# Even rounds: projection tiles 3 to 5 and two HGRN2 levels respread through the RWKV inverse and state-hop stretch of the tensor engine, with the tile-3 gate evacuated earlier

A Trainium2 kernel in raw Bass, reviewed for correctness before it was run.

## The reference

~~~python
import jax, jax.numpy as jnp
from jax import lax
import numpy as np
D_MODEL = 1024
BATCH = 1
SEQ = 512
DEPTH = 2
P_DIM = 256
N_EVEN = (DEPTH + 1) // 2
N_ODD = DEPTH // 2
EPS = 1e-6
A_HEADS = 8
A_HEAD_DIM = 128
A_WIDTH = A_HEADS * A_HEAD_DIM
A_CHUNK = 64
B_HEADS = 16
B_HEAD_DIM = 64
B_WIDTH = B_HEADS * B_HEAD_DIM
B_RANK_W = 64
B_RANK_A = 64
B_LN_EPS = 64e-5
RW_SLAB = 3 * B_WIDTH + B_RANK_W + B_RANK_A
EV_WIDTH = A_WIDTH + B_WIDTH
EV_IN = 3 * A_WIDTH + RW_SLAB + EV_WIDTH
C_HEADS = 8
C_HEAD_DIM = 64
C_WIDTH = C_HEADS * C_HEAD_DIM
C_BLOCK = 256
C_TOPK = 3
C_QCHUNK = 16
D_BLOCKS = 8
D_BLOCK_DIM = 128
D_WIDTH = D_BLOCKS * D_BLOCK_DIM
D_CONV = 4
LRU_C = 8.0
OD_WIDTH = C_WIDTH + D_WIDTH
OD_IN = 3 * C_WIDTH + D_WIDTH + OD_WIDTH
kernel_name = 'hybrid_hgrn2_rwkv7_moba_rglru_trunk'
def _rmsnorm(x, g):
    xf = x.astype(jnp.float32)
    y = xf * lax.rsqrt(jnp.mean(jnp.square(xf), axis=-1, keepdims=True) + EPS)
    return (y * g.astype(jnp.float32)).astype(x.dtype)
def _shift(z):
    return jnp.pad(z, ((0, 0), (1, 0), (0, 0)))[:, :-1]
def _hgrn2(q, f_logit, i, lb):
    bsz, seq, _ = q.shape
    log_f = jnp.logaddexp(jnp.log(lb), jnp.log1p(-lb) + jax.nn.log_sigmoid(f_logit))
    k = -jnp.expm1(log_f)
    q = jax.nn.silu(q)
    nc = seq // A_CHUNK
    def chunks(z):
        return z.reshape(bsz, nc, A_CHUNK, A_HEADS, A_HEAD_DIM).transpose(1, 0, 3, 2, 4)
    causal = jnp.tril(jnp.ones((A_CHUNK, A_CHUNK), dtype=bool))
    def step(state, inp):
        qc, gc, kc, vc = inp
        G = jnp.cumsum(gc, axis=2)
        diff = jnp.where(causal[:, :, None], G[:, :, :, None, :] - G[:, :, None, :, :], -jnp.inf)
        attn = jnp.einsum('bhtk,bhsk,bhtsk->bhts', qc, kc, jnp.exp(diff))
        o = jnp.einsum('bhts,bhsv->bhtv', attn, vc) + jnp.einsum('bhtk,bhkv->bhtv', qc * jnp.exp(G), state)
        g_last = G[:, :, -1:, :]
        state = jnp.exp(g_last[:, :, 0, :, None]) * state + jnp.einsum('bhsk,bhsv->bhkv', kc * jnp.exp(g_last - G), vc)
        return state, o
    s0 = jnp.zeros((bsz, A_HEADS, A_HEAD_DIM, A_HEAD_DIM), q.dtype)
    _, o = lax.scan(step, s0, (chunks(q), chunks(log_f), chunks(k), chunks(i)))
    return o.transpose(1, 0, 3, 2, 4).reshape(bsz, seq, A_HEADS, A_HEAD_DIM)
def _rwkv7(r, k, v, w_lr, a_lr, w0, w2, a0, a2, k_k, k_a, r_k, ln_g, ln_b):
    bsz, seq, _ = r.shape
    hs = (B_HEADS, B_HEAD_DIM)
    heads = lambda z: z.reshape(bsz, seq, B_HEADS, B_HEAD_DIM)
    w = -jax.nn.softplus(-(w0 + jnp.tanh(w_lr) @ w2)) - 0.5
    decay = jnp.exp(-jnp.exp(w))
    a = jax.nn.sigmoid(a0 + a_lr @ a2)
    r, k, v, a, decay = heads(r), heads(k), heads(v), heads(a), heads(decay)
    kk = k * k_k.reshape(hs)
    kk = kk / jnp.maximum(jnp.linalg.norm(kk, axis=-1, keepdims=True), 1e-12)
    k = k * (1.0 + (a - 1.0) * k_a.reshape(hs))
    def step(state, inp):
        rt, wt, kt, vt, kkt, at = inp
        sa = jnp.einsum('bhvk,bhk->bhv', state, -kkt)
        state = state * wt[:, :, None, :] + sa[..., None] * (kkt * at)[:, :, None, :] + vt[..., None] * kt[:, :, None, :]
        return state, jnp.einsum('bhvk,bhk->bhv', state, rt)
    tm = lambda z: jnp.moveaxis(z, 1, 0)
    s0 = jnp.zeros((bsz, B_HEADS, B_HEAD_DIM, B_HEAD_DIM), r.dtype)
    _, y = lax.scan(step, s0, (tm(r), tm(decay), tm(k), tm(v), tm(kk), tm(a)))
    y = jnp.moveaxis(y, 0, 1)
    mu = jnp.mean(y, axis=-1, keepdims=True)
    var = jnp.mean(jnp.square(y - mu), axis=-1, keepdims=True)
    y = (y - mu) * lax.rsqrt(var + B_LN_EPS) * ln_g.reshape(hs) + ln_b.reshape(hs)
    y = y + jnp.sum(r * k * r_k.reshape(hs), axis=-1, keepdims=True) * v
    return y.reshape(bsz, seq, B_WIDTH)
def _moba(q, k, v):
    bsz, seq, _ = q.shape
    nb = -(-seq // C_BLOCK)
    sp = nb * C_BLOCK
    nq = sp // C_QCHUNK
    topk = min(C_TOPK, nb)
    scale = C_HEAD_DIM ** -0.5
    def heads(z):
        z = jnp.pad(z, ((0, 0), (0, sp - seq), (0, 0)))
        return z.reshape(bsz, sp, C_HEADS, C_HEAD_DIM).transpose(0, 2, 1, 3)
    qh, kh, vh = heads(q), heads(k), heads(v)
    kb = kh.reshape(bsz, C_HEADS, nb, C_BLOCK, C_HEAD_DIM)
    vb = vh.reshape(bsz, C_HEADS, nb, C_BLOCK, C_HEAD_DIM)
    qblk = jnp.arange(sp) // C_BLOCK
    gate = jnp.einsum('bhtd,bhnd->bhtn', qh, jnp.mean(kb, axis=3)).astype(jnp.float32)
    gate = jnp.where(jnp.arange(nb)[None, :] < qblk[:, None], gate, -jnp.inf)
    _, idx = lax.top_k(gate, topk)
    valid = idx < qblk[:, None]
    to_chunks = lambda z: jnp.moveaxis(z.reshape(bsz, C_HEADS, nq, C_QCHUNK, z.shape[-1]), 2, 0)
    bi = jnp.arange(bsz)[:, None, None, None]
    hi = jnp.arange(C_HEADS)[None, :, None, None]
    key_off = jnp.arange(C_BLOCK)
    q_off = jnp.arange(C_QCHUNK)
    def attend(args):
        qc, ic, vc_, start = args
        k_sel = kb[bi, hi, ic]
        v_sel = vb[bi, hi, ic]
        blk = start // C_BLOCK
        k_own = lax.dynamic_index_in_dim(kb, blk, axis=2, keepdims=False)
        v_own = lax.dynamic_index_in_dim(vb, blk, axis=2, keepdims=False)
        s_sel = jnp.einsum('bhqd,bhqjkd->bhqjk', qc, k_sel).astype(jnp.float32) * scale
        s_sel = jnp.where(vc_[..., None], s_sel, -jnp.inf).reshape(bsz, C_HEADS, C_QCHUNK, topk * C_BLOCK)
        s_own = jnp.einsum('bhqd,bhkd->bhqk', qc, k_own).astype(jnp.float32) * scale
        causal = (blk * C_BLOCK + key_off)[None, :] <= (start + q_off)[:, None]
        s_own = jnp.where(causal, s_own, -jnp.inf)
        prob = jax.nn.softmax(jnp.concatenate([s_sel, s_own], axis=-1), axis=-1).astype(v.dtype)
        p_sel = prob[..., :topk * C_BLOCK].reshape(bsz, C_HEADS, C_QCHUNK, topk, C_BLOCK)
        p_own = prob[..., topk * C_BLOCK:]
        return jnp.einsum('bhqjk,bhqjkd->bhqd', p_sel, v_sel) + jnp.einsum('bhqk,bhkd->bhqd', p_own, v_own)
    starts = jnp.arange(nq, dtype=jnp.int32) * C_QCHUNK
    o = lax.map(attend, (to_chunks(qh), to_chunks(idx), to_chunks(valid), starts))
    o = o.transpose(1, 2, 0, 3, 4).reshape(bsz, C_HEADS, sp, C_HEAD_DIM)[:, :, :seq]
    return o.transpose(0, 2, 1, 3).reshape(bsz, seq, C_WIDTH)
def _rglru(xr, conv_w, conv_b, wa, ba, wx, bx, lam):
    bsz, seq, _ = xr.shape
    xf = xr.astype(jnp.float32)
    xc = lax.conv_general_dilated(xf, conv_w.astype(jnp.float32)[:, None, :], window_strides=(1,),
                                  padding=[(D_CONV - 1, 0)], dimension_numbers=('NWC', 'WIO', 'NWC'),
                                  feature_group_count=D_WIDTH) + conv_b
    blocks = xc.reshape(bsz, seq, D_BLOCKS, D_BLOCK_DIM)
    r = jax.nn.sigmoid(jnp.einsum('bsnd,nde->bsne', blocks, wa).reshape(bsz, seq, D_WIDTH) + ba)
    i = jax.nn.sigmoid(jnp.einsum('bsnd,nde->bsne', blocks, wx).reshape(bsz, seq, D_WIDTH) + bx)
    log_a = -LRU_C * r * jax.nn.softplus(-lam)
    a = jnp.exp(log_a)
    b = jnp.sqrt(-jnp.expm1(2.0 * log_a)) * (i * xc)
    def combine(lhs, rhs):
        return lhs[0] * rhs[0], rhs[0] * lhs[1] + rhs[1]
    _, h = lax.associative_scan(combine, (a, b), axis=1)
    return h
def _even_layer(x, norm_g, w_in, w_out, lb, hg_norm, mu, w0, w2, a0, a2, k_k, k_a, r_k, ln_g, ln_b):
    bsz, seq, _ = x.shape
    h = _rmsnorm(x, norm_g)
    z = (h @ w_in).astype(jnp.float32)
    za, zb, gate = jnp.split(z, [3 * A_WIDTH, 3 * A_WIDTH + RW_SLAB], axis=-1)
    qa, fa, ia = jnp.split(za, 3, axis=-1)
    zb = zb + (_shift(zb) - zb) * mu
    rb, kb, vb, wlr, alr = jnp.split(zb, [B_WIDTH, 2 * B_WIDTH, 3 * B_WIDTH, 3 * B_WIDTH + B_RANK_W], axis=-1)
    oa = _rmsnorm(_hgrn2(qa, fa, ia, lb), hg_norm.reshape(A_HEADS, A_HEAD_DIM)).reshape(bsz, seq, A_WIDTH)
    ob = _rwkv7(rb, kb, vb, wlr, alr, w0, w2, a0, a2, k_k, k_a, r_k, ln_g, ln_b)
    y = jnp.concatenate([oa, ob], axis=-1) * jax.nn.silu(gate)
    return y.astype(x.dtype) @ w_out
def _odd_layer(x, norm_g, w_in, w_out, conv_w, conv_b, wa, ba, wx, bx, lam):
    h = _rmsnorm(x, norm_g)
    z = h @ w_in
    qc, kc, vc, xd, gate = jnp.split(z, [C_WIDTH, 2 * C_WIDTH, 3 * C_WIDTH, 3 * C_WIDTH + D_WIDTH], axis=-1)
    oc = _moba(qc, kc, vc).astype(jnp.float32)
    od = _rglru(xd, conv_w, conv_b, wa, ba, wx, bx, lam)
    y = jnp.concatenate([oc, od], axis=-1) * jax.nn.silu(gate.astype(jnp.float32))
    return y.astype(x.dtype) @ w_out
def setup_inputs(seed: int = 0) -> dict:
    key = jax.random.key(seed)
    ks = iter(jax.random.split(key, 40))
    nrm = lambda shape, scale: scale * jax.random.normal(next(ks), shape, jnp.float32)
    gain = lambda shape: 1.0 + 0.1 * jax.random.normal(next(ks), shape, jnp.float32)
    uni = lambda shape, lo, hi: jax.random.uniform(next(ks), shape, jnp.float32, lo, hi)
    a8 = uni((N_ODD, D_WIDTH), 0.9, 0.999)
    sig = a8 ** (1.0 / LRU_C)
    lam = jnp.log(sig) - jnp.log1p(-sig)
    return {
        'x': nrm((BATCH, SEQ, D_MODEL), 1.0),
        'p': nrm((DEPTH, BATCH, SEQ, P_DIM), 1.0),
        'ev_norm': gain((N_EVEN, D_MODEL)),
        'ev_w_in': nrm((N_EVEN, D_MODEL, EV_IN), D_MODEL ** -0.5),
        'ev_w_out': nrm((N_EVEN, EV_WIDTH, D_MODEL), EV_WIDTH ** -0.5),
        'hg_lb_logits': 1.0 + nrm((N_EVEN, A_WIDTH), 0.5),
        'hg_norm': gain((N_EVEN, A_WIDTH)),
        'rw_mu': uni((N_EVEN, RW_SLAB), 0.0, 1.0),
        'rw_w0': uni((N_EVEN, B_WIDTH), -6.5, -1.5),
        'rw_w2': nrm((N_EVEN, B_RANK_W, B_WIDTH), 0.5 * B_RANK_W ** -0.5),
        'rw_a0': nrm((N_EVEN, B_WIDTH), 0.1),
        'rw_a2': nrm((N_EVEN, B_RANK_A, B_WIDTH), B_RANK_A ** -0.5),
        'rw_k_k': 0.85 + nrm((N_EVEN, B_WIDTH), 0.05),
        'rw_k_a': 1.0 + nrm((N_EVEN, B_WIDTH), 0.05),
        'rw_r_k': nrm((N_EVEN, B_WIDTH), 0.1),
        'rw_ln_g': gain((N_EVEN, B_WIDTH)),
        'rw_ln_b': nrm((N_EVEN, B_WIDTH), 0.01),
        'od_norm': gain((N_ODD, D_MODEL)),
        'od_w_in': nrm((N_ODD, D_MODEL, OD_IN), D_MODEL ** -0.5),
        'od_w_out': nrm((N_ODD, OD_WIDTH, D_MODEL), OD_WIDTH ** -0.5),
        'lru_conv_w': nrm((N_ODD, D_CONV, D_WIDTH), D_CONV ** -0.5),
        'lru_conv_b': nrm((N_ODD, D_WIDTH), 0.01),
        'lru_wa': nrm((N_ODD, D_BLOCKS, D_BLOCK_DIM, D_BLOCK_DIM), D_BLOCK_DIM ** -0.5),
        'lru_ba': nrm((N_ODD, D_WIDTH), 0.01),
        'lru_wx': nrm((N_ODD, D_BLOCKS, D_BLOCK_DIM, D_BLOCK_DIM), D_BLOCK_DIM ** -0.5),
        'lru_bx': nrm((N_ODD, D_WIDTH), 0.01),
        'lru_lambda': lam,
        'ple_proj': nrm((DEPTH, P_DIM, D_MODEL), P_DIM ** -0.5),
        'ple_gate': nrm((DEPTH, D_MODEL, D_MODEL), D_MODEL ** -0.5),
        'ple_norm': gain((DEPTH, D_MODEL)),
        'final_norm': gain((D_MODEL,)),
    }
def reference(x, p, ev_norm, ev_w_in, ev_w_out, hg_lb_logits, hg_norm, rw_mu, rw_w0, rw_w2, rw_a0, rw_a2,
              rw_k_k, rw_k_a, rw_r_k, rw_ln_g, rw_ln_b, od_norm, od_w_in, od_w_out, lru_conv_w, lru_conv_b,
              lru_wa, lru_ba, lru_wx, lru_bx, lru_lambda, ple_proj, ple_gate, ple_norm, final_norm):
    s = jax.nn.softmax(hg_lb_logits.astype(jnp.float32), axis=0)
    lower_bounds = jnp.maximum(jnp.cumsum(s, axis=0) - s[0], 0.0)
    for i in range(DEPTH):
        j = i // 2
        if i % 2 == 0:
            x = x + _even_layer(x, ev_norm[j], ev_w_in[j], ev_w_out[j], lower_bounds[j], hg_norm[j], rw_mu[j],
                                rw_w0[j], rw_w2[j], rw_a0[j], rw_a2[j], rw_k_k[j], rw_k_a[j], rw_r_k[j],
                                rw_ln_g[j], rw_ln_b[j])
        else:
            x = x + _odd_layer(x, od_norm[j], od_w_in[j], od_w_out[j], lru_conv_w[j], lru_conv_b[j],
                               lru_wa[j], lru_ba[j], lru_wx[j], lru_bx[j], lru_lambda[j])
        x = x + (p[i] @ ple_proj[i]) * jax.nn.sigmoid(_rmsnorm(x, ple_norm[i]) @ ple_gate[i])
    return _rmsnorm(x, final_norm)
_drawn_inputs = setup_inputs
def setup_inputs(seed=0):
    import zlib
    import numpy as np
    out = dict(_drawn_inputs(seed))
    spreads = {}
    factors = {'rw_w2': 8.0,
     'rw_a0': 4.62,
     'rw_k_k': 17.207,
     'rw_k_a': 3.231,
     'rw_ln_b': 8.0,
     'lru_conv_b': 3.638,
     'lru_ba': 64.0,
     'lru_bx': 64.0}
    for name, (base, spread) in spreads.items():
        noise = np.random.default_rng([zlib.crc32(name.encode()), seed]).standard_normal(out[name].shape)
        drawn = base * np.exp(spread * noise) if base else spread * noise
        out[name] = __import__('jax').numpy.asarray(drawn.astype(out[name].dtype))
    for name, factor in factors.items():
        out[name] = (out[name] * factor).astype(out[name].dtype)
    return out
~~~

## The kernel before

This version passed the check below.

Parts that the change does not touch are left out, as marked.

~~~python
from contextlib import ExitStack
import numpy as np
import concourse.bass as bass
from concourse import mybir
F32 = mybir.dt.float32
F32R = mybir.dt.float32r
U8 = mybir.dt.uint8
ALU = mybir.AluOpType
ACT = mybir.ActivationFunctionType
T = 512
D = 1024
P = 128
KC = D // P
CH = 4
L = T // CH
RC = 8
RL = T // RC
EPS = 1e-6
LN_EPS = 64e-5
KAPPA = float(np.exp(-0.5))
LN2 = float(np.log(2.0))
EV_ROUNDS = 8
OD_ROUNDS = 4
TILES = 8
LEVELS = 7
N_MASK = LEVELS * 2 * P + T + P + 7 * P + 2 * RL
EV_UNITS = 2 * (TILES * EV_ROUNDS + 1)
# ... lines 28 to 31 left out
U_ODD = U_PRJ1 + 4
U_OUT1 = U_ODD + 2 * TILES * OD_ROUNDS
U_GAT1 = U_OUT1 + 3 * KC
N_UNITS = U_GAT1 + 2 * KC
ODD_OUTPUTS = (0, 1, 2, 4, 5, 6, 7, 8, 9, 3, 10, 11)
SLOTS = 4
(MU_K, MU_R, MU_V, W0, A0, K_K, K_A, R_K, LN_G, LN_B, LB_LOGIT, HG_G,
 OMU_K, OMU_R, OMU_V, LB, OLB) = range(17)
N_EV, N_EVP = 12, 17
CW0, CW1, CW2, CW3, CONV_B, BA, BX, LAM, CNEG, CPOS = range(10)
N_OD, N_ODP = 8, 10
PER_ROUND = dict(
# ... lines 44 to 46 left out
    par_dve=15, par_exp=1, par_lam=4, zeroed=1, masks_set=1, bias_set=4,
    free0=4, free1=4, cur_e=1, cur_r=1, cur_t=1, lr_shift=1, lr_ready=1, sig_gb=1, sig_q=1, sig_f=1, fk=2, sig_ga=1, shifted=3,
    hg_lvl=8, hg_even=14, hg_qk=8, hg_masked=8, hg_vt=1, hg_vtok=1, hg_kt=1, hg_ktok=1, hg_kv=1,
    hg_state=3, hg_o=1, hg_sq=1, hg_ssq=1, hg_ln=1, hg_rstd=1, hg_n=1, hg_y=1,
# ... lines 51 to 70 left out
def bank_turn(i, j):
# ... lines 72 to 75 left out
    return j // 2
def freed(i, j):
    return count(f"free{j % 2}", i, bank_turn(i, j))
def trunk(nc, xT, pT, wall, par_e, par_o, gains, w2a2, lru_w, masks, out):
    ctx = ExitStack()
    with ctx:
        def sb(name, shape, dt=F32):
            return ctx.enter_context(nc.sbuf_tensor(name, shape, dt))
        sem = {n: ctx.enter_context(nc.semaphore(n)) for n in PER_ROUND}
        raw_loaded = [ctx.enter_context(nc.semaphore(f"raw_loaded{i}")) for i in range(SLOTS)]
        x_loaded = [ctx.enter_context(nc.semaphore(f"x_loaded{i}")) for i in range(4)]
        masks_loaded = ctx.enter_context(nc.semaphore("masks_loaded"))
        x_again = ctx.enter_context(nc.semaphore("x_again"))
        const_loaded = ctx.enter_context(nc.semaphore("const_loaded"))
        w2_loaded = ctx.enter_context(nc.semaphore("w2_loaded"))
        lru_loaded = ctx.enter_context(nc.semaphore("lru_loaded"))
        p_loaded = ctx.enter_context(nc.semaphore("p_loaded"))
        stored = ctx.enter_context(nc.semaphore("stored"))
        vector_copies = ctx.enter_context(nc.semaphore("vector_copies"))
        splits = ctx.enter_context(nc.semaphore("splits"))
# ... lines 96 to 110 left out
        psum = ctx.enter_context(nc.psum_tensor("psum", [P, 8, T], F32))
# ... lines 112 to 123 left out
        start = used[0]
        hq, hk, hf, hv, sig_a, sig_b, g_a = (place(T) for _ in range(7))
        qp = place(4 * T).rearrange("p (r t) -> p r t", r=4)
        kr = place(4 * T).rearrange("p (r t) -> p r t", r=4)
# ... lines 128 to 131 left out
        h_state = place(3 * P)
        wr, wk, wv, g_b = (place(T) for _ in range(4))
        shift = place(T + 8)
        t1, t2, w_a = (place(T) for _ in range(3))
# ... lines 136 to 230 left out
        def _(pool):
            def split_unit(g, slot, first=False):
                u = g * SLOTS + slot
                pool.wait_ge(raw_loaded[slot], 16 * (g + 1))
                if not first:
                    pool.wait_ge(sem["units_done"], count("units_done", u - SLOTS))
                pool.sem_inc(splits, 1)
# ... lines 238 to 241 left out
            for slot in range(SLOTS):
                split_unit(0, slot, first=True)
            with pool.Fori(1, N_UNITS // SLOTS) as g:
                for slot in range(SLOTS):
# ... lines 246 to 249 left out
        def _(pe):
# ... lines 251 to 268 left out
            def tile(r, j, unit0, free, first_free, stage=None):
                half_tile(r, j, 0, unit0, free, first_free, stage)
                half_tile(r, j, 1, unit0, free, first_free, stage)
            def part_tile(i, j, first, end, stage=None):
                o = bank[j % 2][:, :]
                turn = bank_turn(i, j)
                if first == 0:
                    if turn:
                        pe.wait_ge(sem[f"free{j % 2}"], count(f"free{j % 2}", i, turn - 1))
                    elif not (isinstance(i, int) and i == 0):
                        pe.wait_ge(sem[f"free{j % 2}"], count(f"free{j % 2}", i - 1, 3))
                for c in range(first, end):
                    u = tile_unit(i, j) + c // 4
                    slot = (u if isinstance(i, int) else 2 * j + c // 4) % SLOTS
                    if c % 4 == 0 or c == first:
                        pe.wait_ge(sem["w_ready"], u + 1)
                    if stage is not None:
# ... lines 286 to 329 left out
            def token_rows(r, n, head):
                if n == 0:
                    pe.wait_ge(sem["rw_bonus"], count("rw_bonus", r))
                    if head:
                        pe.wait_ge(sem["free1"], freed(r + 1, 1))
                    else:
                        pe.wait_ge(sem["prj_evac"], count("prj_evac", 0, 1))
                elif n == 1:
                    if head:
                        pe.wait_ge(sem["free0"], freed(r + 1, 2))
                else:
                    pe.wait_ge(sem["rw_tok"], count("rw_tok", r, n - 1))
# ... lines 342 to 344 left out
                for p in range(4):
                    at = slice(p * P, (p + 1) * P)
                    if n == 0:
                        last = mm(o[:, at], wv[:, at], centre)
                    elif n == 3:
                        g, grp = p // 2, p % 2
                        last = pe.transpose(o[:, at], ar[:, g, 2 * grp:2 * grp + 2, 0, :], ident)
# ... lines 352 to 412 left out
            def value_rows(r):
# ... lines 414 to 419 left out
                last.then_inc(sem["rw_g"], 1)
            def state_sums(r, first):
                if first:
                    pe.wait_ge(sem["rw_ge"], count("rw_ge", r))
                    pe.wait_ge(sem["rw_tok"], count("rw_tok", r, 2))
                for p in range(4):
                    for g in range(2):
                        for e in range(2):
                            o = bank[2 + g][rows[e], 64 * p:64 * p + 64]
                            if first:
                                mm(o, rw_m[rows[g], e, p, 3, :], v_tok[rows[g], e, p, :], p == 0, False)
                            else:
                                last = mm(o, rw_m[rows[g], e, p, 2, :], uw[rows[g], p // 2, p % 2, e, 0, :], False, True)
                if not first:
                    last.then_inc(sem["rw_nu"], 1)
            def output_sums(r, first):
                for p in range(4):
                    for g in range(2):
                        for e in range(2):
                            o = bank[2 + g][rows[e], 256 + 64 * p:256 + 64 * p + 64]
                            if first:
                                mm(o, v_tok[rows[g], e, p, :], rw_m[rows[g], e, p, 5, :], False, False)
                            else:
# ... lines 443 to 451 left out
            def transitions(r):
# ... lines 453 to 459 left out
                last.then_inc(sem["rw_mr"], 1)
            def hop(r, c):
                if c == 1:
                    pe.wait_ge(sem["rw_np"], count("rw_np", r))
# ... lines 464 to 475 left out
            def hg_values(r):
                pe.wait_ge(sem["free0"], freed(r, 4))
                pe.wait_ge(sem["hg_masked"], count("hg_masked", r, 0))
                for c in range(CH):
                    last = pe.transpose(H0[:, c * L:(c + 1) * L], hv[:, c * L:(c + 1) * L], ident)
                last.then_inc(sem["hg_vt"], 1)
            def hg_level(r, lvl):
# ... lines 483 to 486 left out
                if lvl == 2:
                    pe.wait_ge(sem["hg_vtok"], count("hg_vtok", r))
                elif lvl > 2:
                    pe.wait_ge(sem["hg_masked"], count("hg_masked", r, lvl - 2))
                keys = hk if lvl == 0 else kr[:, lvl % 4, :]
# ... lines 492 to 504 left out
                    last = mm(H1[64:P, odd], hk[:, odd], hq[:, odd])
                last.then_inc(sem["hg_qk"], 1)
            def hg_keys(r):
                pe.wait_ge(sem["hg_lvl"], count("hg_lvl", r, 7))
                pe.wait_ge(sem["hg_even"], count("hg_even", r, 13))
                pe.wait_ge(sem["hg_masked"], count("hg_masked", r, 6))
                for c in range(CH - 1):
                    last = pe.transpose(H0[:, c * L:(c + 1) * L], kr[:, 3, c * L:(c + 1) * L], ident)
                last.then_inc(sem["hg_kt"], 1)
            def hg_changes(r):
                pe.wait_ge(sem["hg_ktok"], count("hg_ktok", r))
                for c in range(CH - 1):
                    last = mm(H0[:, c * L:(c + 1) * L], h_ktok[:, c * L:(c + 1) * L], h_vtok[:, c * L:(c + 1) * L])
                last.then_inc(sem["hg_kv"], 1)
            def hg_outputs(r):
                pe.wait_ge(sem["hg_masked"], count("hg_masked", r, 7))
                for c in range(CH):
                    at = slice(c * L, (c + 1) * L)
                    mm(H1[:, at], h_vtok[:, at], attn[:, at], c == 0, c == 0)
                for c in range(1, CH):
                    at = slice(c * L, (c + 1) * L)
                    pe.wait_ge(sem["hg_state"], count("hg_state", r, c - 1))
                    last = mm(H1[:, at], h_state[:, (c - 1) * P:c * P], qp[:, 3, at], False, True)
                last.then_inc(sem["hg_o"], 1)
            def hg_norm(r):
                pe.wait_ge(sem["hg_sq"], count("hg_sq", r))
                mm(H0[:, :], ones, hk).then_inc(sem["hg_ssq"], 1)
            def even_round(i, head=True, pair=True):
                r = i - 1
                first = is_first(i)
                def t(j, start=0, end=KC):
                    if head or j == 3:
                        part_tile(i, j, start, end, 0 if first and j == 3 else None)
                def level(lvl):
                    if head:
                        hg_level(i, lvl)
                def embedding(m):
                    if not head:
                        if m == 0:
                            pe.wait_ge(sem["free0"], count("free0", EV_ROUNDS - 1, 3))
                            pe.wait_ge(sem["free1"], freed(EV_ROUNDS, 3))
                        else:
                            pe.wait_ge(sem["prj_evac"], count("prj_evac", 0, m - 1))
                        if m == 2:
                            pe.wait_ge(sem["rw_tok"], count("rw_tok", r, 3))
                        embed(0, m, U_PRJ0, (0, 1))
                if pair:
                    low_rank(r)
                if first or not head:
                    t(3)
                t(0, 0, 4)
                if pair:
                    key_norm(r)
                    hg_norm(r)
                t(0, 4, KC)
                if pair and not is_first(r):
                    head_var(r - 1)
                t(1, 0, 4)
                if pair:
                    bonus(r)
                t(1, 4, KC)
                t(2)
                embedding(0)
                embedding(1)
                if pair:
                    products(r)
                    turned_products(r)
                    token_rows(r, 0, head)
                    token_rows(r, 1, head)
                    inverse_pt(r, 1, 0)
                    inverse_pt(r, 1, 1)
                    key_products(r, 0)
                    inverse_n(r, 1, 0)
                    inverse_n(r, 1, 1)
                    key_products(r, 1)
                    for lvl in range(2, 5):
                        inverse_pt(r, lvl, 0)
                        inverse_pt(r, lvl, 1)
                        if lvl == 4:
                            value_rows(r)
                        elif head:
                            t(3, lvl - 2, lvl - 1)
                        inverse_n(r, lvl, 0)
                        inverse_n(r, lvl, 1)
                        if lvl < 4:
                            token_rows(r, lvl, head)
                        elif head:
                            t(3, 2, 3)
                    inverse_pt(r, 5, 0)
                    inverse_pt(r, 5, 1)
                    if head:
                        t(3, 3, 4)
                    inverse_last(r, 0)
                    inverse_last(r, 1)
                    state_sums(r, True)
                    output_sums(r, True)
                    solved_rows(r, 0)
                    solved_rows(r, 1)
                if head and not first:
                    t(3, 4, 6)
                embedding(2)
                if pair:
                    transitions(r)
                    output_sums(r, False)
                    state_sums(r, False)
                if head and not first:
                    t(3, 6, KC)
                embedding(3)
                for c in range(1, 5):
                    if pair:
                        hop(r, c)
                    t(4, 2 * c - 2, 2 * c)
                if pair:
                    hop(r, 5)
                t(5, 0, 2)
                if pair:
                    hop(r, 6)
                t(5, 2, 4)
                level(0)
                level(1)
                if pair:
                    state_outputs(r)
                if head:
                    hg_values(i)
                t(5, 4, KC)
                level(2)
                level(3)
                t(6)
                level(4)
                level(5)
                t(7, 0, 4)
                level(6)
                if head:
                    hg_diagonal(i)
                    hg_keys(i)
                t(7, 4, 6)
                if head:
                    hg_changes(i)
                t(7, 6, KC)
                if head:
                    hg_outputs(i)
            for i in range(EV_ROUNDS):
                even_round(i, pair=i > 0)
            even_round(EV_ROUNDS, head=False)
            head_var(EV_ROUNDS - 1)
            def out_projection(stage, unit0, n_chunks, y_from):
                ring = lambda c: (c - n_chunks) % 8
                for c in range(n_chunks - 4):
                    pe.wait_ge(sem["y_split"], count("y_split", 0, y_from + c))
                    for half in range(2):
                        if stage == 2 and c == 0 and half == 1:
                            pe.wait_ge(sem["mo_y"], count("mo_y", OD_ROUNDS - 1))
                        u = unit0 + 2 * c + half
# ... lines 658 to 672 left out
            def gate_projection(stage, unit0):
                for c in range(4):
                    pe.wait_ge(sem["h_ready"], count("h_ready", stage, c))
                    for half in range(2):
                        u = unit0 + 2 * c + half
                        pe.wait_ge(sem["w_ready"], count("w_ready", u))
                        for k in range(4):
                            n = 4 * half + k
                            if c == 0 and n < 7:
                                pe.wait_ge(sem["x_added"], count("x_added", stage - 1, n + 1))
                            elif c == 0:
                                pe.wait_ge(sem["ln_done"], count("ln_done", stage))
                            last = split_products(bank[(n + 1) % 8], u % SLOTS, k, h_split[:, c, :], h_split[:, KC + c, :],
# ... lines 686 to 719 left out
            def mo_scores(r, qt):
                w = (qt + 1) * L
                if qt:
                    pe.wait_ge(sem["mo_exp"], count("mo_exp", r, 2 * qt - 1))
                elif not (isinstance(r, int) and r == 0):
                    pe.wait_ge(sem["ru_i"], count("ru_i", r - 1, 1))
                pe.wait_ge(sem["ofree1"], count("ofree1", r, 0))
# ... lines 727 to 765 left out
            def odd_round(i):
                first = isinstance(i, int) and i == 0
                for j in range(4):
                    tile(i, j, U_ODD, "ofree", first and j < 2, 2 if first and j == 0 else None)
                ru_gates(i, 0)
                mo_scores(i, 0)
# ... lines 772 to 793 left out
        def _(act):
            def f(o, i, func, bias=0.0, scale=1.0, **kw):
                return act.activation(o, i, func, bias=bias, scale=scale, **kw)
            def tile_done(r, j, unit0=None):
                act.wait_ge(sem["units_done"], (tile_unit(r, j) if unit0 is None else r * 2 * TILES + unit0 + 2 * j) + 2)
            def is_first(r):
# ... lines 800 to 827 left out
            def output_high(unit0, n_chunks, y_from, rows, c):
                if c == 0:
                    act.wait_ge(sem["units_done"], EV_UNITS if unit0 == U_OUT0 else unit0)
                elif c == 6:
                    act.wait_ge(sem["units_done"], unit0)
                if c >= 8:
# ... lines 834 to 851 left out
            def level_copies(r, lvl):
# ... lines 853 to 856 left out
                if lvl >= 4:
                    act.wait_ge(sem["hg_qk"], count("hg_qk", r, lvl - 4))
                elif lvl == 3 and not is_first(r):
                    act.wait_ge(sem["hg_kt"], count("hg_kt", r - 1))
                keys = hk if lvl == 1 else kr[:, (lvl - 1) % 4, :]
                f(halves(qp[:, lvl % 4, :], m)[0], halves(qp[:, (lvl - 1) % 4, :], m)[0], ACT.Copy).then_inc(sem["hg_even"], 1)
                f(halves(kr[:, lvl % 4, :], m)[1], halves(keys, m)[1], ACT.Copy).then_inc(sem["hg_even"], 1)
            def shifted(i, n, j):
                tile_done(i, j)
                if n == 0:
                    act.wait_ge(sem["cur_e"], count("cur_e", i))
                    if is_first(i):
                        act.wait_ge(sem["free1"], freed(0, 3))
                    else:
                        act.wait_ge(sem["free1"], freed(i - 1, 7))
                else:
                    act.wait_ge(sem[f"free{(j - 1) % 2}"], freed(i, j - 1))
                f(shift[:, 1:T + 1], bank[j % 2][:, :], ACT.Copy, scale=cur_e[:, MU_K + n:MU_K + n + 1]).then_inc(sem["shifted"], 1)
            def token_rows(r, n):
# ... lines 876 to 908 left out
            def even_round(i, head=True, pair=True):
# ... lines 910 to 914 left out
                if is_first(i):
                    tile_done(0, 3)
                    act.wait_ge(sem["zeroed"], count("zeroed", 0))
                    f(shift[:, 1:T + 1], bank[1][:, :], ACT.Copy, scale=mu_lr[:, 0:1]).then_inc(sem["lr_shift"], 1)
                    act.wait_ge(sem["free1"], freed(0, 3))
                    f(lr[0:64, :], lr[0:64, :], ACT.Tanh).then_inc(sem["lr_ready"], 1)
                if pair:
                    act.wait_ge(sem["cur_r"], count("cur_r", r))
                    act.wait_ge(sem["rw_wx"], count("rw_wx", r))
                    f(e_neg[:, :, 1:RL + 1], R0[:, :].rearrange("p (c t) -> p c t", c=RC), ACT.Sigmoid, bias=cur_r[:, W0:W0 + 1]).then_inc(sem["rw_sw"], 1)
                    act.wait_ge(sem["rw_ax"], count("rw_ax", r))
                    f(w_a, R1[:, :], ACT.Sigmoid, bias=cur_r[:, A0:A0 + 1]).then_inc(sem["rw_av"], 1)
                    if head:
                        act.dma_start(w2_slot[0:64, 0, :], w2a2[bass.ds(i, 1), 0:64, :]).then_inc(w2_loaded, 16)
# ... lines 929 to 944 left out
                if not head:
                    tile_done(i, 3)
                    act.wait_ge(sem["free1"], freed(i - 1, 3))
                    f(sig_a, bank[1][:, :], ACT.Sigmoid).then_inc(sem["sig_gb"], 1)
                    split_embedding(0, EV_UNITS)
                    embedding_tiles(0, 0, U_PRJ0, (0, 1))
                    embedding_tiles(0, 1, U_PRJ0, (0, 1))
                if head:
                    tile_done(i, 0)
                    f(sig_b, bank[0][:, :], ACT.Sigmoid).then_inc(sem["sig_q"], 1)
                if pair:
                    if is_first(r):
                        act.wait_ge(sem["zeroed"], count("zeroed", 0))
                    f(xinv.rearrange("p r (n t) -> p (r n) t", t=64), ident64.unsqueeze(1).to_broadcast([P, RC, RL]),
                      ACT.Copy).then_inc(sem["rw_reset"], 1)
                if head:
                    tile_done(i, 1)
                    if pair and not is_first(r):
                        act.wait_ge(sem["free1"], freed(i - 1, 3))
                    f(sig_a, bank[1][:, :], ACT.Sigmoid).then_inc(sem["sig_f"], 1)
                    act.wait_ge(sem["free0"], freed(i, 0))
                    f(sig_b, bank[1][:, :], ACT.Sigmoid, scale=-1.0).then_inc(sem["free1"], 1)
                    tile_done(i, 2)
                    act.wait_ge(sem["fk"], count("fk", i, 0))
                    f(sig_a, bank[0][:, :], ACT.Sigmoid).then_inc(sem["sig_ga"], 1)
                if pair:
                    token_rows(r, 0)
                    token_rows(r, 1)
                    for lvl in range(1, 6):
                        inverse_pt(r, lvl, 0)
                        inverse_pt(r, lvl, 1)
                        if lvl in (2, 3):
                            token_rows(r, lvl)
                        elif lvl == 4:
                            value_rows(r)
                    solved_rows(r)
                if not head:
                    for c in range(3):
                        high(c)
                    embedding_tiles(0, 2, U_PRJ0, (0, 1))
                if head:
                    level_copies(i, 1)
                if pair:
                    transitions(r)
                if head:
                    level_copies(i, 2)
                    if pair:
                        tile_done(i, 3)
                        act.wait_ge(sem["free0"], freed(i, 2))
                        f(sig_a, bank[1][:, :], ACT.Sigmoid).then_inc(sem["sig_gb"], 1)
                    level_copies(i, 3)
                    tile_done(i, 4)
                    if pair:
                        act.wait_ge(sem["hg_vt"], count("hg_vt", r))
                    f(hv, bank[0][:, :], ACT.Copy).then_inc(sem["free0"], 1)
                    level_copies(i, 4)
                    act.wait_ge(sem["hg_vt"], count("hg_vt", i))
                    f(h_vtok, H0[:, :], ACT.Copy).then_inc(sem["hg_vtok"], 1)
                    shifted(i, 0, 5)
                    level_copies(i, 5)
                if pair:
                    if not head:
                        for c in range(3, 6):
                            high(c)
                        embedding_tiles(0, 3, U_PRJ0, (0, 1))
                    out_squares(r)
                    if not head:
                        act.dma_start(x, xT).then_inc(x_again, 16)
                if head:
                    act.wait_ge(sem["free1"], freed(i, 5))
                    f(t1, wk, ACT.Square, scale=cur_e[:, K_K:K_K + 1]).then_inc(sem["rw_ksq"], 1)
                    level_copies(i, 6)
                    shifted(i, 1, 6)
                    level_copies(i, 7)
                    act.wait_ge(sem["hg_kt"], count("hg_kt", i))
                    f(h_ktok[:, 0:3 * L], H0[:, 0:3 * L], ACT.Copy).then_inc(sem["hg_ktok"], 1)
                    shifted(i, 2, 7)
                    act.wait_ge(sem["hg_o"], count("hg_o", i))
                    f(hk, H1[:, :], ACT.Square).then_inc(sem["hg_sq"], 1)
            even_round(0, pair=False)
            even_round(1)
            with act.Fori(2, EV_ROUNDS) as i:
                even_round(i)
# ... lines 1028 to 1039 left out
            def gates(stage, between=None):
                for n in range(KC):
                    if n == 2 and between:
                        between()
                    act.wait_ge(sem["gate_z"], count("gate_z", stage // 2, n))
                    f(sg[:, n % 2, :], sg[:, n % 2, :], ACT.Sigmoid).then_inc(sem["gate_sig"], 1)
                    if n:
                        squares(stage + 1, n - 1)
# ... lines 1048 to 1098 left out
            def odd_round(i, last=False):
# ... lines 1100 to 1103 left out
                act.dma_start(lru_slot, lru_w[i] if isinstance(i, int) else lru_w[bass.ds(i, 1), :, :, :]).then_inc(lru_loaded, 16)
                tile_done(i, 0, U_ODD)
                lru_input(i, 0)
                tile_done(i, 1, U_ODD)
                act.wait_ge(sem["conv_pad"], count("conv_pad", 0))
                f(mq, bank[1][:, :], ACT.Copy).then_inc(sem["ofree1"], 1)
                if not is_first(i):
                    lru_scales(i - 1)
                    lru_roots(i - 1)
                tile_done(i, 3, U_ODD)
                f(mv, bank[1][:, :], ACT.Copy).then_inc(sem["ofree1"], 1)
                weights(i, 0)
# ... lines 1116 to 1118 left out
                for n in range(2 * CH):
# ... lines 1120 to 1122 left out
                    if n == 0:
                        tile_done(i, 4, U_ODD)
                        lru_input(i, 1)
                for b in range(2):
                    at = 6 if b == 0 else 2
                    act.wait_ge(sem["ru_r_mm"], count("ru_r_mm", i, b))
                    f(u_r[b], bank[at][:, :], ACT.Sigmoid, bias=cur_o[:, BA, b:b + 1]).then_inc(sem["ru_r"], 1)
                    act.wait_ge(sem["ru_i_mm"], count("ru_i_mm", i, b))
                    f(u_i[b], bank[at + 1][:, :], ACT.Sigmoid, bias=cur_o[:, BX, b:b + 1]).then_inc(sem["ru_i"], 1)
                if last:
                    output_high(U_OUT1, 4 + KC, 2 * KC, ODD_OUTPUTS, 0)
# ... lines 1134 to 1136 left out
                for n, free in ((0, ("ofree1", 2)), (1, ("ofree0", 3)), (2, ("ofree1", 3))):
                    act.wait_ge(sem[free[0]], count(free[0], i, free[1]))
                    f(osig[:, n, :], og[:, n, :], ACT.Sigmoid).then_inc(sem["o_sig"], 1)
            odd_round(0)
            with act.Fori(1, OD_ROUNDS - 1) as i:
# ... lines 1142 to 1155 left out
        def _(dve):
            def is_first(r):
                return isinstance(r, int) and r == 0
            def tile_done(r, j, unit0=0):
                dve.wait_ge(sem["units_done"], r * 2 * TILES + unit0 + 2 * j + 2)
            def stt(o, a, scalar, b, op0, op1):
# ... lines 1162 to 1240 left out
            def masked_copy(dst, mask, src):
                dve.sem_inc(vector_copies, 1)
                return dve.copy_predicated(dst, mask, src)
            def gated(i, j, ready, sig, dst):
                dve.wait_ge(sem[ready], count(ready, i - 1 if j == 3 else i))
                if j == 3 and not is_first(i - 1):
                    dve.wait_ge(sem["rw_y"], count("rw_y", i - 2))
                dve.tensor_tensor(dst, bank[j % 2][:, :], sig, ALU.mult).then_inc(sem[f"free{j % 2}"], 1)
            def mixed(i, n, j, dst):
                dve.wait_ge(sem["shifted"], count("shifted", i, n))
                stt(dst, bank[j % 2][:, :], cur_e[:, OMU_K + n:OMU_K + n + 1], shift[:, 0:T], ALU.mult, ALU.add).then_inc(sem[f"free{j % 2}"], 1)
            def level(r, lvl, parts=(0, 1)):
                if lvl == 0:
                    dve.wait_ge(sem["fk"], count("fk", r, 1))
# ... lines 1255 to 1276 left out
            def masked(r, lvl):
# ... lines 1278 to 1280 left out
                if lvl == LEVELS - 1:
                    dve.tensor_copy(halves(attn[0:64], 64)[1], halves(bank[4][0:64], 64)[1]).then_inc(sem["hg_masked"], 1)
                elif lvl < LEVELS:
                    m = 1 << lvl
                    _, dst = halves(attn, m)
# ... lines 1286 to 1389 left out
            def pair_out(r, cur):
# ... lines 1391 to 1397 left out
                stt(y[:, KC + r, :] if isinstance(r, int) else y[:, bass.ds(r + KC, 1), :].rearrange("p a t -> p (a t)"),
                           y_sq, cur[:, LN_B:LN_B + 1], g_b, ALU.add, ALU.mult).then_inc(sem["rw_y"], 1)
            def even_round(i, head=True, pair=True):
                r = i - 1
# ... lines 1402 to 1426 left out
                if head:
                    gated(i, 0, "sig_q", sig_b, hq)
                if pair:
                    head_out(r)
                    if not is_first(r):
                        pair_out(r - 1, cur_t)
                    bonus(r)
                if not head:
                    split_embedding(0)
                    gated(i, 3, "sig_gb", sig_a, g_b)
                if head:
                    dve.wait_ge(sem["free1"], freed(i, 1))
                    if pair:
                        dve.wait_ge(sem["hg_y"], count("hg_y", r))
                    dve.tensor_scalar(hf, sig_a, cur_e[:, OLB:OLB + 1], cur_e[:, LB:LB + 1], ALU.mult, ALU.add).then_inc(sem["fk"], 1)
                    dve.tensor_scalar(hk, sig_b, cur_e[:, OLB:OLB + 1], None, ALU.mult).then_inc(sem["fk"], 1)
                    level(i, 0)
                    gated(i, 2, "sig_ga", sig_a, g_a)
                if pair:
                    dve.wait_ge(sem["rw_reset"], count("rw_reset", r))
                    for grp in range(2):
                        strict(r, grp)
                        inverse_start(r, grp)
                    upto(r)
                    inverse_pt(r, 1, 0)
                    inverse_pt(r, 1, 1)
                    for lvl in range(1, 5):
                        inverse_n(r, lvl, 0)
                        inverse_n(r, lvl, 1)
                        if lvl <= 2:
                            key_masks(r, lvl - 1)
                        inverse_pt(r, lvl + 1, 0)
                        inverse_pt(r, lvl + 1, 1)
                    inverse_last(r, 0)
                    inverse_last(r, 1)
                    solved_rows(r)
                def between(what, *args):
                    if head:
                        what(i, *args)
                between(level, 1)
                if pair:
                    state_sums(r)
                    hop_add(r, 1)
                    state_readers(r)
                    between(level, 2, (0,))
                    hop_state(r, 1)
                    hop_add(r, 2)
                    between(level, 2, (1,))
                    hop_state(r, 2)
                    hop_add(r, 3)
                    between(level, 3, (0,))
                    hop_state(r, 3)
                    hop_add(r, 4)
                    between(level, 3, (1,))
                    hop_state(r, 4)
                    hop_add(r, 5)
                    if head:
                        gated(i, 3, "sig_gb", sig_a, g_b)
                    hop_state(r, 5)
                    hop_add(r, 6)
                    hop_state(r, 6)
                    between(masked, 0)
                else:
                    level(i, 2)
                    level(i, 3)
                    masked(i, 0)
                if not head:
                    for c in range(4):
                        low(c)
                if head:
                    masked(i, 1)
                    level(i, 4)
                    mixed(i, 0, 5, wk)
                    level(i, 5)
                    masked(i, 2)
                    masked(i, 3)
                    level(i, 6)
                    mixed(i, 1, 6, wr)
                    masked(i, 4)
                    level(i, 7)
                    masked(i, 5)
                    masked(i, 6)
                    masked(i, 7)
                    states(i)
                    mixed(i, 2, 7, wv)
            even_round(0, pair=False)
            even_round(1)
            with dve.Fori(2, EV_ROUNDS) as i:
                even_round(i)
            even_round(EV_ROUNDS, head=False)
            pair_out(EV_ROUNDS - 1, cur_r)
# ... lines 1518 to 1591 left out
            def gate_tile(i, n, j):
                tile_done(i, j, U_ODD)
                dve.tensor_copy(og[:, n, :], bank[j % 2][:, :]).then_inc(sem[f"ofree{j % 2}"], 1)
            def gate(i, n):
# ... lines 1596 to 1613 left out
            def odd_round(i, last=False):
# ... lines 1615 to 1620 left out
                if not is_first(i):
                    lru_differences(i - 1)
                tile_done(i, 2, U_ODD)
                dve.tensor_copy(mk, bank[0][:, :]).then_inc(sem["ofree0"], 1)
                if not is_first(i):
# ... lines 1626 to 1670 left out
def kernel(**inputs):
# ... lines 1672 to 1729 left out
    for lvl in range(LEVELS):
# ... lines 1731 to 1734 left out
        m8[:, lvl * 256:(lvl + 1) * 256] = np.tile(pairs, (1, 4))
        if lvl < 6:
# ... lines 1737 to 1739 left out
            m8[:, 2432 + lvl * P:2432 + (lvl + 1) * P] = np.tile(pairs, (1, 4))
            if lvl == 5:
                pairs = (row // (2 * m) == late[None] // (2 * m)) & (row % (2 * m) < m)
                m8[:, 3200:3328] = np.tile(pairs, (1, 4))
    m8[:, 1792:2304] = np.tile(np.eye(P), (1, 4))
# ... lines 1745 to 1760 left out
    d = {n: nc.dram_tensor(n, v.shape, mybir.dt.from_np(v.dtype), kind="ExternalInput").ap() for n, v in arrays.items()}
    out = nc.dram_tensor("out", (P, KC, T), F32, kind="ExternalOutput").ap()
# ... lines 1763 to 1767 left out
~~~

## The change

The tensor engine waits on ScalarE or VectorE at each step of the RWKV chunk inverse and of the state hops, so the change spreads single-chunk pieces of the next projection tiles into those gaps. Tile 3 is now finished during inverse levels 1 to 4, tile 4 starts around the last level, and tile 5 and HGRN2 levels 0 and 1 go between the hops. Because tile 3 ends sooner, its sigmoid on ScalarE and its `gated` product on VectorE move ahead of `solved_rows`. This frees bank 1 in time for tile 5.

~~~diff
--- before.py
+++ after.py
@@ -534,8 +534,11 @@
                 first = is_first(i)
                 def t(j, start=0, end=KC):
                     if head or j == 3:
                         part_tile(i, j, start, end, 0 if first and j == 3 else None)
+                def filler(j, start, end):
+                    if head:
+                        part_tile(i, j, start, end)
                 def level(lvl):
                     if head:
                         hg_level(i, lvl)
                 def embedding(m):
@@ -573,56 +576,64 @@
                     token_rows(r, 1, head)
                     inverse_pt(r, 1, 0)
                     inverse_pt(r, 1, 1)
                     key_products(r, 0)
+                    filler(3, 0, 1)
                     inverse_n(r, 1, 0)
                     inverse_n(r, 1, 1)
                     key_products(r, 1)
+                    filler(3, 1, 2)
                     for lvl in range(2, 5):
                         inverse_pt(r, lvl, 0)
                         inverse_pt(r, lvl, 1)
                         if lvl == 4:
                             value_rows(r)
-                        elif head:
-                            t(3, lvl - 2, lvl - 1)
+                        filler(3, 2 * lvl - 2, 2 * lvl - 1)
                         inverse_n(r, lvl, 0)
                         inverse_n(r, lvl, 1)
                         if lvl < 4:
                             token_rows(r, lvl, head)
-                        elif head:
-                            t(3, 2, 3)
+                        filler(3, 2 * lvl - 1, 2 * lvl)
                     inverse_pt(r, 5, 0)
                     inverse_pt(r, 5, 1)
-                    if head:
-                        t(3, 3, 4)
+                    filler(4, 0, 1)
                     inverse_last(r, 0)
                     inverse_last(r, 1)
+                    filler(4, 1, 2)
                     state_sums(r, True)
                     output_sums(r, True)
                     solved_rows(r, 0)
                     solved_rows(r, 1)
-                if head and not first:
-                    t(3, 4, 6)
+                else:
+                    t(4, 0, 2)
+                t(4, 2, 4)
                 embedding(2)
                 if pair:
                     transitions(r)
                     output_sums(r, False)
                     state_sums(r, False)
-                if head and not first:
-                    t(3, 6, KC)
+                t(4, 4, 6)
                 embedding(3)
-                for c in range(1, 5):
-                    if pair:
-                        hop(r, c)
-                    t(4, 2 * c - 2, 2 * c)
-                if pair:
-                    hop(r, 5)
-                t(5, 0, 2)
-                if pair:
-                    hop(r, 6)
-                t(5, 2, 4)
+                if pair:
+                    hop(r, 1)
+                t(4, 6, 7)
+                if pair:
+                    hop(r, 2)
+                t(4, 7, KC)
+                t(5, 0, 1)
+                if pair:
+                    hop(r, 3)
+                t(5, 1, 2)
+                if pair:
+                    hop(r, 4)
                 level(0)
                 level(1)
+                if pair:
+                    hop(r, 5)
+                t(5, 2, 3)
+                if pair:
+                    hop(r, 6)
+                t(5, 3, 4)
                 if pair:
                     state_outputs(r)
                 if head:
                     hg_values(i)
@@ -976,8 +987,12 @@
                         if lvl in (2, 3):
                             token_rows(r, lvl)
                         elif lvl == 4:
                             value_rows(r)
+                    if head:
+                        tile_done(i, 3)
+                        act.wait_ge(sem["free0"], freed(i, 2))
+                        f(sig_a, bank[1][:, :], ACT.Sigmoid).then_inc(sem["sig_gb"], 1)
                     solved_rows(r)
                 if not head:
                     for c in range(3):
                         high(c)
@@ -987,12 +1002,8 @@
                 if pair:
                     transitions(r)
                 if head:
                     level_copies(i, 2)
-                    if pair:
-                        tile_done(i, 3)
-                        act.wait_ge(sem["free0"], freed(i, 2))
-                        f(sig_a, bank[1][:, :], ACT.Sigmoid).then_inc(sem["sig_gb"], 1)
                     level_copies(i, 3)
                     tile_done(i, 4)
                     if pair:
                         act.wait_ge(sem["hg_vt"], count("hg_vt", r))
@@ -1458,8 +1469,10 @@
                         inverse_pt(r, lvl + 1, 0)
                         inverse_pt(r, lvl + 1, 1)
                     inverse_last(r, 0)
                     inverse_last(r, 1)
+                    if head:
+                        gated(i, 3, "sig_gb", sig_a, g_b)
                     solved_rows(r)
                 def between(what, *args):
                     if head:
                         what(i, *args)
@@ -1479,10 +1492,8 @@
                     hop_add(r, 4)
                     between(level, 3, (1,))
                     hop_state(r, 4)
                     hop_add(r, 5)
-                    if head:
-                        gated(i, 3, "sig_gb", sig_a, g_b)
                     hop_state(r, 5)
                     hop_add(r, 6)
                     hop_state(r, 6)
                     between(masked, 0)
~~~

## The check

The check is the build for the chip, then a run in the instruction-level simulator with its race detector on. The run must end, and the outputs must be finite and agree with the reference within bounds. The ways it can end:

A. it passes
B. a data race: two accesses to the same memory (SBUF, PSUM or DRAM) that nothing orders, a PSUM bank conflict among them
C. a semaphore race: a wait that different increments can meet, or an increment or clear that is not ordered with a wait and can change what the wait sees
D. deadlock or hang: instructions wait on each other for ever, whether the build finds the cycle, the simulator stops, or the run times out
E. NaN or inf turns up in an output or on the way
F. wrong values: finite, but they differ from the reference by more than the check allows
G. a read of memory that was never written or still holds another tile's data, or an access out of bounds
H. the build refuses the kernel: no space, an operand or instruction that the hardware rules do not allow, or a check of the builder such as low-precision accumulation
I. the chip stops the program with an error

## The review, before the run

**Tile coverage and unit order.** For `pair and head`, tile 3 gets chunks 0-1 at level 1, then `2*lvl-2` and `2*lvl-1` for lvl 2, 3 and 4. That is 0..7, each once. Tile 4 gets 0, 1, 2-4, 4-6, 6, 7. Tile 5 gets 0, 1, 2, 3, then `t(5, 4, KC)`. Units are still consumed in order 3, 4, 5, so the weight ring and `units_done` keep their sequence. Round 0 takes `else: t(4, 0, 2)`. In the tail round `filler` does nothing, and `t` only acts for j == 3. Safe.

**Gate path.** `sig_gb` is still incremented once in each of rounds 1 to 7 and once in the tail.
- ScalarE waits `tile_done(i, 3)` after its `inverse_pt(r, 5, 1)`. The tensor engine issues chunk 7 of tile 3 before that product, so there is no cycle.
- `sig_a` is overwritten only after `freed(i, 2)`, the last read by `gated(i, 2, ...)`.
- `g_b` is protected by the `rw_y` wait inside `gated`, and `pair_out(r - 1, cur_t)` is earlier in the same VectorE round.
- `free1` still goes tile 1, 3, 5, 7, each increment ordered after the one before. Tile 5 waits `freed(i, 3)`, which now comes before `solved_rows`.

**Bank 0, tile 4.** `embedding(2)` waits `rw_tok` number 3, which shows that the later token rows sit in bank 0. `filler(4, 0, 1)` comes after `inverse_n(r, 4, *)`. That should need ScalarE's `inverse_pt(r, 4, *)`, issued after its `token_rows(r, 3)`, so the read of bank 0 is covered. `value_rows` appears to use bank 2 or 3, since `state_sums` waits `rw_ge` before writing those banks.

**Levels 0 and 1 before hops 5 and 6.** Their inputs, VectorE `level(i, 1)` and ScalarE `level_copies(i, 1)`, precede the hops. `hg_values` still waits `hg_masked` 0 after hop 6. This is safe provided the hops do not write the HGRN2 banks; their bank lines are not shown.

**Bank 1, tile 3: least trusted.** `token_rows(r, 0, head)` waits `pe.wait_ge(sem["free1"], freed(r + 1, 1))`. In the tail it waits for embedding 1's evacuation instead. Both mean that it writes bank 1. ScalarE reads that bank in its own `token_rows(r, 0)` and signals `rw_tok`.

Tile 3 then overwrites bank 1. Its only bank wait is `count(f"free{j % 2}", i, turn - 1)`, that is, tile 1 freed. The same count was already satisfied before the token rows were written, so it says nothing about ScalarE's read.

Before the change, chunk 0 of tile 3 came after `inverse_n(r, 1, *)`. Those products need ScalarE's `inverse_pt(r, 1, *)`, which follows its `token_rows(r, 0)` and `token_rows(r, 1)`. The old order was therefore safe through that chain.

Now `filler(3, 0, 1)` sits after `key_products(r, 0)` and before `inverse_n(r, 1, 0)`. Between the bank-1 write and this filler the tensor engine passes:
- `token_rows(r, 1)`, which waits `free0` from VectorE's `gated(i, 2)`;
- `inverse_pt(r, 1, *)`, fed by VectorE's `inverse_start`;
- `key_products(r, 0)`, whose operands and banks look VectorE-fed.

No visible wait there depends on a ScalarE instruction at or after `token_rows(r, 0)`. The first explicit `rw_tok` wait is `token_rows(r, 2)`, later still. In time ScalarE probably finishes first, but nothing orders its read before the write. The Trainium skill's PSUM page requires semaphore guarding per bank and quadrant, reads included. It first arises in round 1, the first with `pair`. A hidden `rw_tok` wait in `key_products` would close this.

**Numerics, shapes, build.** Accumulation order within each tile is unchanged, and there are no new operands or allocations.

Chances: A 27%, B 59%, C 2%, D 5%, E 1%, F 3%, G 1%, H 1%, I 1%.

Forecast: B

## The result

The version failed with a data race.

~~~text
PsumBankConflict: PSUM bank conflict (core 0): PE WRITE(psum) and the earlier Activation READ(psum) both use PSUM bank 1, partitions 0-31, and nothing orders them: the earlier instruction is Activation instruction #67 and engine PE is only synchronized with Activation instructions through #66. Two engines may not access one 2048-byte PSUM bank within the same 32-partition quadrant at the same time, reads included and whether or not their bytes overlap (here partitions 0-127 on Activation and 0-127 on PE): the bank is one single-ported RAM per partition and the hardware does not arbitrate. On trn2 the NEFF runs to completion and NRT reports TRAINIUM_NC_ERROR_TYPE_PSUM_COLLISION (NRT_EXEC_COMPLETED_WITH_ERR, code 1004), a colliding read can return corrupted data and a colliding Activation or DVE write is mostly dropped; measured for every pairing of a PE write, an Activation read or write and a DVE read or write in one block, clean across quadrants and across banks. Order the two with a semaphore wait, or put them on different banks. (neuron-cc's scheduler fences such pairs, in a pass concourse does not run; Tile serializes the accesses to each PSUM bank.)
Prior Instruction I-9250 : ACT Activation wait:S[rw_tr]>=1 out=[dt.float32@mix_set+21396:[[28800, 128], [64, 2], [128, 4], [1, 64]]] in=[dt.float32@psum_set+512:[[4096, 128], [64, 2], [128, 4], [1, 64]], 0, 1, 0] func=ActivationFunctionType.Copy  update:S[rw_tok]++1
Current Instruction I-745 :  PE Matmult wait:S[w_ready]>=23 out=[dt.float32@psum_set+512:[[4096, 128], [1, 512]]] in=[dt.float32r@h_split_set:[[8192, 128], [1, 512]], dt.float32r@w_hi_set+1024:[[2048, 128], [1, 128]]] start_tensor_calc=True stop_tensor_calc=False tile_size=(128, 128) tile_position=(0, 0) 
~~~

## The repair

A later version passed the same check. Against the failing version:

~~~diff
--- before.py
+++ after.py
@@ -571,18 +571,19 @@
                 embedding(1)
                 if pair:
                     products(r)
                     turned_products(r)
                     token_rows(r, 0, head)
                     token_rows(r, 1, head)
                     inverse_pt(r, 1, 0)
                     inverse_pt(r, 1, 1)
                     key_products(r, 0)
+                    pe.wait_ge(sem["rw_tok"], count("rw_tok", r, 0))
                     filler(3, 0, 1)
                     inverse_n(r, 1, 0)
                     inverse_n(r, 1, 1)
                     key_products(r, 1)
                     filler(3, 1, 2)
                     for lvl in range(2, 5):
                         inverse_pt(r, lvl, 0)
                         inverse_pt(r, lvl, 1)
                         if lvl == 4:
~~~

## Why

The fault is the new call `filler(3, 0, 1)`, placed after `key_products(r, 0)` and before `inverse_n(r, 1, 0)`. It starts tile 3 in bank 1 while ScalarE may still be reading token rows from that bank.

**The instructions in the message.** The later one is a matmul into `psum_set+512`, which is bank 1 because a bank holds 512 fp32 words. It carries `wait:S[w_ready]>=23`. `part_tile` waits for `u + 1`, so u is 22.

Round 0 issues eight tiles, with tile 3 at its head, and these take units 0 to 15. Round 1 then uses 16-17, 18-19 and 20-21 for tiles 0, 1 and 2. Unit 22 therefore holds chunks 0 to 3 of tile 3 in round 1, the first round with `pair`. `start_tensor_calc=True` fits a first chunk.

The earlier instruction is a ScalarE copy out of bank 1. It waits `S[rw_tr]>=1` and updates `S[rw_tok]++1`. That is ScalarE's `token_rows(r, 0)` with r = 0.

**Why nothing orders them.** On the tensor engine, `token_rows(r, 0, head)` waits `pe.wait_ge(sem["free1"], freed(r + 1, 1))`, meaning tile 1 has left the bank, and then writes the rows. Tile 3's own bank wait is `count(f"free{j % 2}", i, turn - 1)`, the same count. It was met before the rows were written, so it says nothing about ScalarE's later read.

On the way from that write to the filler, the last visible link back to ScalarE runs through `token_rows(r, 1, head)`. It waits `freed(r + 1, 2)`, which VectorE's `gated(i, 2, "sig_ga", sig_a, g_a)` increments after waiting on `sig_ga`. In ScalarE's code the `sig_ga` sigmoid comes directly before `token_rows(r, 0)`. This fits the message that PE is synchronized only "through #66" while the read is #67.

`inverse_pt(r, 1, *)` and `key_products(r, 0)` evidently added no later link. The first printed `rw_tok` wait on the tensor engine in this stretch is in `token_rows(r, 2, head)`, after the filler.

**Why the old order passed.** Chunk 0 of tile 3 used to follow `inverse_n(r, 1, *)` and `inverse_pt(r, 2, *)`. ScalarE's `inverse_pt(r, 1, *)` comes after both of its early `token_rows` calls. A dependence on its result would order the read indirectly. Which wait carried that is in lines left out.

**The repair.** It adds one line before the filler, `pe.wait_ge(sem["rw_tok"], count("rw_tok", r, 0))`. `rw_tok` is raised by the very copy named in the message, so the write now follows the read's completion. This cures the race and does not merely silence the check. It adds no cycle: ScalarE's copy waits `rw_tr` for rows that the tensor engine has already issued.

In the tail round the wait also runs, although `filler` does nothing there. It is harmless, because ScalarE still performs `token_rows(r, 0)`.

The rest of the change stays as it was in the version that passed: the tile 4 fillers, HGRN2 levels 0 and 1 between the hops, and the earlier `sig_gb` and `gated(i, 3, ...)`. None of it is part of the fault.

**Not settled.** Moving the first filler behind `inverse_n(r, 1, 1)` might also serve, but that was not run. The message does not show whether the two accesses overlapped in time, only that nothing orders them.

## On a chip

Harm is possible on a chip: the Trainium skill's PSUM page says the hardware does not arbitrate a TensorE write against a ScalarE read in one bank and quadrant, so an overlap can end with status 1004 and wrong data in the read. If the matmul wrote before the copy read, the token rows would simply be lost, as follows from the code. Whether the two would meet in time on hardware is not shown.

## The review in hindsight

The review was right, and named the exact pair of accesses, the bank and the first round. The deciding step was its observation that tile 3's bank wait "was already satisfied before the token rows were written, so it says nothing about ScalarE's read". It then listed what the tensor engine passes between the write and the filler, and found that no visible wait "depends on a ScalarE instruction at or after `token_rows(r, 0)`".

It also compared with the old position of the chunk and inferred that the order had been held indirectly, through ScalarE's `inverse_pt(r, 1, *)`. It left open a hidden wait in `key_products`, which was fair because that code is not printed. The run shows there was none that helped.

One small remark has no support: "In time ScalarE probably finishes first". No timing was shown, and the verdict rightly did not rest on it.

## What to carry to other kernels

When work is moved earlier into a gap, list every other user of its PSUM bank since the last wait that guards it, borrowed uses included. A "bank free" count says nothing about a use of the bank that begins after the count is raised; the reader of a second tenant between two turns must itself be ordered before the next write, by a wait on that reader's semaphore or by a chain that can be traced. If the old place was safe only through a chain of other dependences, moving past one link of that chain means checking the order again, and adding a direct wait if nothing else holds it.
